# A change to a kernel

A Trainium2 kernel in raw Bass. Each change is traced through the code before it is run; then its result is given, and at the end why.

## The inputs

From the reference program:

~~~python
D_MODEL = 1024
BATCH = 1
SEQ = 512
DEPTH = 2
N_MIXERS = 2
SSM_GROUP = 16
SSM_GROUPS = D_MODEL // SSM_GROUP
SSM_STATE = 64
CONV_WIDTH = 3
FFN_HIDDEN = ((8 * D_MODEL + 3 * 256 - 1) // (3 * 256)) * 256
N_SSM_LAYERS = (DEPTH + 1) // 2
N_CONV_LAYERS = DEPTH // 2
RMS_EPS = 1e-6
DT_MIN = 1e-3
DT_MAX = 1e-1
N_ATTN_LAYERS = (DEPTH + 1) // 2
N_HGRN_LAYERS = DEPTH // 2
ATTN_HEAD_DIM = 64
ATTN_HEADS = D_MODEL // ATTN_HEAD_DIM
DILATED_PATTERNS = ((128, 1), (512, 4), (2048, 16))
N_GROUPS = len(DILATED_PATTERNS)
ROPE_THETA = 10000.0
HGRN_EXPAND = 128
HGRN_HEADS = D_MODEL // HGRN_EXPAND
HGRN_DK = HGRN_EXPAND
HGRN_DV = D_MODEL // HGRN_HEADS
HGRN_CHUNK = 64
D_FF = 4 * D_MODEL
LN_EPS = 1e-5
DEEPNORM_ALPHA = (2 * DEPTH) ** 0.25
DEEPNORM_BETA = (8 * DEPTH) ** -0.25
F32 = jnp.float32
_drawn_inputs = setup_inputs
def setup_inputs(seed=0):
    out = dict(first_inputs(seed))
    for name, value in second_inputs(seed + 1).items():
        if name != "x":
            out[name + "_2"] = value
    return out
def setup_inputs(seed=0):
    import zlib
    import numpy as np
    out = dict(_drawn_inputs(seed))
    spreads = {}
    factors = {'norm1_g': 4.498,
     'norm2_g': 6.319,
     'b_ada': 2.91,
     'ssm_a_re': 64.0,
     'ssm_a_im': 47.384,
     'ssm_log_step': 55.64,
     'ssm_b_re': 64.0,
     'ssm_b_im': 64.0,
     'ssm_c_re': 64.0,
     'ssm_c_im': 64.0,
     'final_g': 2.819,
     'hgrn_norm_g_2': 24.077,
     'lb_logits_2': 8.0}
    for name, (base, spread) in spreads.items():
        noise = np.random.default_rng([zlib.crc32(name.encode()), seed]).standard_normal(out[name].shape)
        drawn = base * np.exp(spread * noise) if base else spread * noise
        out[name] = __import__('jax').numpy.asarray(drawn.astype(out[name].dtype))
    for name, factor in factors.items():
        out[name] = (out[name] * factor).astype(out[name].dtype)
    return out
~~~

## The kernel

This version passes the check below. Parts that the changes do not touch are left out, as marked.

~~~python
import math
from contextlib import ExitStack
import numpy as np
from concourse import mybir
from concourse.alu_op_type import AluOpType as ALU
F32 = mybir.dt.float32
F32R = mybir.dt.float32r
BF16 = mybir.dt.bfloat16
I32 = mybir.dt.int32
ACT = mybir.ActivationFunctionType
AX = mybir.AxisListType
P = 128
D = 1024
T = 512
KT = D // P
HALF = 4 * 512
FFN0 = 2816
FFN1 = 4096
DFF_CHUNKS0 = (8, 8, 6)
# ... lines 20 to 23 left out
N_ADA = 24
NEG = -1.0e30
P_SSM = 0
P_FFN_A = P_SSM + 4
P_CONV = P_FFN_A + 17
P_CONVO = P_CONV + 8
P_FFN_B = P_CONVO + 2
P_ATTN = P_FFN_B + 17
P_ATTNO = P_ATTN + 24
P_FFN_C = P_ATTNO + 2
P_HGRN = P_FFN_C + 16
P_HGRNO = P_HGRN + 8
P_FFN_D = P_HGRNO + 2
N_PAIRS = P_FFN_D + 16
# ... lines 38 to 47 left out
def build(nc, debug, xT, xU, cT, adaw, bada, norms, s5a, s5bc, s5d, wstream, convw, lnp, hgn, lbl,
          rot, masks, hmask, consts, jsel, gsel, out, dbg=None):
    with ExitStack() as ctx:
# ... lines 51 to 55 left out
        X = sb("X", [P, KT, T])
        Gh = sb("Gh", [P, KT, T], F32R)
        Gl = sb("Gl", [P, KT, T], F32R)
        raw = sb("raw", [P, 2, HALF])
# ... lines 60 to 62 left out
        MODS = sb("MODS", [P, 96])
# ... lines 64 to 73 left out
        PS = ctx.enter_context(nc.psum_tensor("PS", [P, 8, 512], F32))
# ... lines 75 to 77 left out
        c_act = sb("c_act", [P, D], c=s5)
# ... lines 79 to 94 left out
        Et = sb("Et", [P, 2, 2, 9, 4, 16], c=s5)
# ... lines 96 to 100 left out
        Kf = sb("Kf", [P, 8, P], c=s5)
        u_s = sb("u_s", [P, 2, T], c=s5)
        U_s = sb("U_s", [P, 2, 8, NC_S5], c=s5)
# ... lines 104 to 115 left out
        tmp = sb("tmp", [P, 4, T])
        nv = sb("nv", [P, 3, T])
# ... lines 118 to 138 left out
        SS = sb("SS", [P, 7, P], c=hg)
# ... lines 140 to 142 left out
        adab = sb("adab", [P, 2, HALF], c=cv)
        c_act2 = sb("c_act2", [P, D], c=cv)
# ... lines 145 to 149 left out
        raw_in = [sem("raw_in0"), sem("raw_in1")]
        ada_used = sem("ada_used")
        ada2_in = [sem("ada2_in0"), sem("ada2_in1")]
        ada2_used, c2_in, c2_act = sem("ada2_used"), sem("c2_in"), sem("c2_act")
        split_h = sem("split_h")
        split_l = sem("split_l")
        acc_ready = sem("acc_ready")
        free_act = sem("free_act")
        free_dve = sem("free_dve")
# ... lines 159 to 161 left out
        nm_x = sem("nm_x")
        nm_sq = sem("nm_sq")
        nm_mm = sem("nm_mm")
        nm_xs = sem("nm_xs")
# ... lines 166 to 171 left out
        class Order:
            def __init__(self, eng, s):
                self.eng, self.s, self.n = eng, s, 0
            def step(self, ins):
                ins.then_inc(self.s, 1)
                self.n += 1
            def sync(self):
                self.eng.wait_ge(self.s, self.n)
# ... lines 180 to 182 left out
        s5_s = {n: sem("s5_" + n) for n in (
            "fir", "mods", "cact", "ab", "sel", "rn", "ru", "abu", "tab", "e", "f", "tr", "ftc", "kx", "kf", "inc",
            "xin", "inter", "yi", "y", "yv", "g", "gh", "gl", "u", "prm_a", "prm_v")}
# ... lines 186 to 195 left out
        HID = {"A": 0, "CV": 22, "B": 30, "C": 52, "D": 84}
        @block.sync
        def _(sp):
            for dst, src in ((cst[:, 0:3 * P], consts[:, :]), (c_act[:, :], cT), (S5A[:, :, :], s5a), (BC[:, :, :, :], s5bc),
                             (BM[:, :], hmask[:, 4 * P + T:4 * P + T + 64]), (NRM[:, :, :], norms),
                             (bada_s[:, :], bada[:, 0:48]), (S5D[:, :], s5d), (GS[:, :, :], gsel), (JS[:, :, :], jsel)):
                sp.dma_start(dst, src).then_inc(consts_in, 16)
            sp.dma_start(X[:, :, :], xT).then_inc(x_in, 16)
            for a in range(2):
                sp.dma_start(raw[:, a, :], adaw[a]).then_inc(raw_in[a], 16)
            sp.dma_start(XU[:, :, :], xU).then_inc(xu_in, 16)
            for a in range(2, N_ADA):
                sp.wait_ge(ada_used, a - 1)
                sp.dma_start(raw[:, a % 2, :], adaw[a]).then_inc(raw_in[a % 2], 16)
            for dst, src in ((LNP[:, :, :], lnp), (CW[:, :, :], convw), (HG[:, :], hgn), (LB[:, 0:2, :], lbl), (bada2[:, :], bada[:, 48:96])):
                sp.dma_start(dst, src).then_inc(late_in, 16)
            def load(p, widths, first=False):
                for h in range(2):
                    if first:
                        sp.wait_ge(ada_used, N_ADA - 1 + h)
                    else:
                        sp.wait_ge(split_l, 2 * p - 1 + h)
                    sp.dma_start(raw[:, h, 0:widths[h]], wstream[p][:, h * HALF:h * HALF + widths[h]]).then_inc(raw_in[h], 16)
# ... lines 219 to 253 stand in the diff
                    mm(PS[:, bank + 1, :], ones_d, nv[:, 0, :], start=True, stop=True).then_inc(nm_mean, 1)
            pe.wait_ge(consts_in, 160)
            norm_sums(0, 7, None)
# ... lines 257 to 298 left out
            for t in range(KT):
# ... lines 300 to 313 left out
                for g in range(8):
                    e, i = g // 4, g % 4
                    r = slice(64 * e, 64 * e + 64)
                    for c in range(2):
                        last = mm(PS[0:64, 5 + g // 4, (g % 4) * P:(g % 4) * P + P], Xin[r, c, i, 0:NC_S5],
                                  Et[r, b, c, 1:9, i, :], start=c == 0, stop=c == 1)
# ... lines 320 to 326 left out
            def wait_pair(p):
                pe.wait_ge(split_l, 2 * p + 2)
# ... lines 329 to 335 stand in the diff
                    if ready is not None and m == 0:
                        ready(k)
                    c0 = (k // 4) * HALF + (k % 4) * w + m * P
                    o = PS[:, 4 * s + m, :]
                    mm(o, Wh[:, s, c0:c0 + P], xl[:, k, :], start=k == 0, stop=False)
                    mm(o, Wl[:, s, c0:c0 + P], xh[:, k, :], start=False, stop=False)
                    last = mm(o, Wh[:, s, c0:c0 + P], xh[:, k, :], start=False, stop=k == kt - 1)
                    if k == kt - 1:
                        last.then_inc(acc_ready, 1 if m < nt - 1 else 5 - nt)
                if by_k:
                    for k in range(kt):
                        for m in range(nt):
                            one(k, m)
                else:
# ... lines 350 to 355 stand in the diff
                return lambda k: pe.wait_ge(hid_l, first + k + 1)
            def swiglu(p0, n, name):
                h0 = HID[name]
                p, done = p0, 0
                for ci, tiles in enumerate(DFF_CHUNKS0):
                    for j in range(tiles // 2):
                        first = ci == 0 and j == 0
# ... lines 363 to 372 stand in the diff
                        p = p0 + 4 * ci + j
# ... lines 374 to 398 stand in the diff
            for un in range(8):
                p = P_ATTN + 3 * un
                product(p, p % 2, KT, 4, Hh, Hl, by_k=un == 0, ready=after_norm(4) if un == 0 else None)
                product(p + 1, (p + 1) % 2, KT, 2, Hh, Hl)
# ... lines 403 to 414 left out
                pe.wait_ge(free_act, p2 + 1)
                pe.wait_ge(free_dve, p2 + 1)
# ... lines 417 to 441 left out
                for g in range(8):
# ... lines 443 to 450 left out
                    for j in range(6):
                        last = nc.tensor.transpose(PS[:, 4 + j // 4, (j % 4) * P:(j % 4) * P + P], Pr[:, j * P:(j + 1) * P], ident)
# ... lines 453 to 463 stand in the diff
                product(p, 0, KT, 4, Hh, Hl, by_k=un == 0, ready=after_norm(6) if un == 0 else None)
                wait_pair(p + 1)
# ... lines 466 to 475 left out
                for h in range(2):
# ... lines 477 to 484 left out
                    last.then_inc(hg_s["kt"], 1)
# ... lines 486 to 499 left out
                                          start=False, stop=c % 2 == 1, skip_group_check=True)
                    last.then_inc(hg_s["o"], 1)
# ... lines 502 to 518 stand in the diff
            def rsqrt_estimate(n):
                act.wait_ge(nm_v, n + 1)
                o.link(A(nv[:, 1, :], nv[:, 2, :], ACT.Ln))
                A(Rn[:, :], nv[:, 1, :], ACT.Exp, scale=-0.5).then_inc(nm_r0, 1)
            def split(p, widths):
                s = p % 2
                for h in range(2):
                    act.wait_ge(raw_in[h], 16 * (N_ADA // 2 + p + 1))
                    if h == 0 and p >= 2:
                        act.wait_ge(acc_ready, 4 * (p - 1))
                    nc.scalar.copy(Wh[:, s, h * HALF:h * HALF + widths[h]], raw[:, h, 0:widths[h]]).then_inc(split_h, 1)
            def ahead(p):
# ... lines 531 to 538 stand in the diff
                    if shift is None:
                        nc.scalar.copy(Hh[:, k, :], X[:, k, :]).then_inc(nm_h, 1)
# ... lines 541 to 543 left out
            A(c_act[:, :], c_act[:, :], ACT.Silu).then_inc(s5_s["cact"], 1)
# ... lines 545 to 558 left out
            for t in range(KT):
# ... lines 560 to 570 left out
                nc.scalar.copy(Gh[:, t, :], yg[:, :]).then_inc(s5_s["gh"], 1)
            act.wait_ge(s5_s["gl"], KT)
            act.wait_ge(s5_s["y"], KT)
            act.wait_ge(s5_s["mods"], 1)
            split(0, half_width(0))
            for j in range(4):
                p = P_SSM + j
# ... lines 578 to 581 left out
                    act.wait_ge(acc_ready, 4 * p + 3 + m)
                    A(tmp[:, m, :], PS[:, 4 * (p % 2) + 2 + m, :], ACT.Sigmoid).then_inc(hid_t, 1)
# ... lines 584 to 591 stand in the diff
                act.sem_inc(free_act, 1)
            def up_pair(p, func, g0, nt):
                ahead(p)
                for m in range(nt):
# ... lines 596 to 600 left out
                hc[0] += nt
                act_free(hc[0])
                for m in range(nt):
                    t = hc[1] + m
                    act.wait_ge(hid_f, 8 + t + 1)
                    nc.scalar.copy(Gh[:, g0 + m, :], tmp[:, t % 4, :]).then_inc(hid_h, 1)
                hc[1] += nt
            def down_pair(p):
                ahead(p)
                act.sem_inc(free_act, 1)
            def swiglu(p0):
                p = p0
                for tiles in DFF_CHUNKS0:
                    for j in range(tiles // 2):
                        up_pair(p, ACT.Silu, 2 * j, 2)
                        p += 1
                    for _ in range(2):
                        down_pair(p)
                        p += 1
# ... lines 620 to 626 stand in the diff
            A(LB[:, 2, :], LB[:, 2, :], ACT.Sigmoid).then_inc(lb_done, 1)
            for j in range(8):
                p = P_CONV + j
# ... lines 630 to 637 left out
                nc.scalar.copy(Gh[:, j, :], tmp[:, 3, :]).then_inc(hid_h, 1)
                hc[1] += 1
            for j in range(2):
                down_pair(P_CONVO + j)
            norm(3, lambda k: MODS[:, 72 + k:73 + k])
# ... lines 643 to 645 left out
            for un in range(8):
                p = P_ATTN + 3 * un
                for q in range(3):
                    ahead(p + q)
                    s = (p + q) % 2
                    if q == 2:
# ... lines 652 to 654 left out
                        act.sem_inc(free_act, 1)
                        continue
                    for m in range((4, 2)[q]):
# ... lines 658 to 661 left out
                        for a in range(4):
                            ins = nc.scalar.copy(swp[32 * a:32 * a + 32, :], PS[32 * (a ^ 1):32 * (a ^ 1) + 32, 4 * s + m, :])
                        ins.then_inc(at_s["swap"], 1)
                    act.wait_ge(at_s["swap"], nsw)
                    act.sem_inc(free_act, 1)
                for g in range(8):
# ... lines 668 to 672 left out
                    A(Pr[:, :], PS[:, b:b + 2, :].rearrange("p b n -> p (b n)")[:, 0:768], ACT.Exp, bias=sm[:, 0, g % 4:g % 4 + 1],
                      scale=0.125, accum_out=sm[:, 1, g % 4:g % 4 + 1]).then_inc(at_s["p"], 1)
# ... lines 675 to 681 left out
            def sq_relu(p0):
                for ci in range(4):
                    for j in range(4):
                        p = p0 + 4 * ci + j
                        if j < 2:
                            up_pair(p, ACT.Relu, 4 * j, 4)
                        else:
                            down_pair(p)
            sq_relu(P_FFN_C)
            norm(6, lambda k: LNP[:, 3, k:k + 1])
            for un in range(4):
# ... lines 693 to 698 left out
                for h in range(2):
# ... lines 700 to 705 left out
                    if h == 1:
                        act.wait_ge(hg_s["sg"], 3 * (g + 1))
                        act.sem_inc(free_act, 2)
                    act.wait_ge(hg_s["f"], g + 1)
                    A(tmp[:, 0, :], tmp[:, 1, :], ACT.Ln).then_inc(hg_s["ln"], 1)
# ... lines 711 to 715 left out
                    act.wait_ge(hg_s["kt"], g + 1)
# ... lines 717 to 721 left out
                    o.link(A(nv[:, 1, :], nv[:, 2, :], ACT.Ln))
                    A(Rn[:, :], nv[:, 1, :], ACT.Exp, scale=-0.5).then_inc(hg_s["r0"], 1)
                    act.wait_ge(hg_s["on"], g + 1)
                    nc.scalar.copy(Gh[:, g, :], tmp[:, 0, :]).then_inc(hg_s["gh"], 1)
            for j in range(2):
# ... lines 727 to 733 stand in the diff
        def _(dve):
            o = Order(dve, v_ord)
            V_ = nc.vector
            TT, TS, STT = V_.tensor_tensor, V_.tensor_scalar, V_.scalar_tensor_tensor
            link, step, sync = o.link, o.step, o.sync
            def low(p, widths):
                s = p % 2
                for h in range(2):
                    dve.wait_ge(split_h, 2 * p + h + 1)
                    w = slice(h * HALF, h * HALF + widths[h])
                    TT(Wl[:, s, w], raw[:, h, 0:widths[h]], Wh[:, s, w].bitcast(F32), ALU.subtract).then_inc(split_l, 1)
            def ahead(p):
                if p + 1 < N_PAIRS:
                    low(p + 1, half_width(p + 1))
            def newton(r, v, a, b):
                link(TT(a, r, r, ALU.mult))
                link(STT(b, a, -0.5, v, ALU.mult, ALU.mult))
# ... lines 751 to 756 stand in the diff
                link(TS(r, x, -87.0, 88.0, ALU.max, ALU.min))
                link(TS(q, r, 1.0 / math.log(2.0), 12582912.0, ALU.mult, ALU.add))
                link(TS(n, q, -12582912.0, None, ALU.add))
                link(STT(r, n, -0.693359375, r, ALU.mult, ALU.add))
                link(STT(r, n, 2.12194440e-4, r, ALU.mult, ALU.add))
# ... lines 762 to 768 left out
            lr, dt, li = pr[0], pr[1], S5A[:, 1, :]
            link(TS(lr, S5A[:, 0, :], -1e-4, None, ALU.min))
# ... lines 771 to 776 stand in the diff
            c1, c2 = 6.28125, 2 * math.pi - 6.28125
            c2h = float(np.float32(np.round(c2 * 2 ** 20) / 2 ** 20))
            link(STT(pr[6], pr[5], -c1, pr[4], ALU.mult, ALU.add))
            link(STT(pr[6], pr[5], -c2h, pr[6], ALU.mult, ALU.add))
# ... lines 781 to 786 stand in the diff
            link(TS(cos, pr[7], -2.0, 1.0, ALU.mult, ALU.add))
            ar, ai = AP_[:, 0, :, :], AP_[:, 1, :, :]
            step(V_.memset(ar[:, 0, :], 1.0))
            step(V_.memset(ai[:, 0, :], 0.0))
            step(TT(ar[:, 1, :], pr[3], cos, ALU.mult))
            link(TT(ai[:, 1, :], pr[3], sin, ALU.mult))
            def cmul(dr, di, xr, xi, yr, yi, t0, t1):
                step(TT(t0, xr, yr, ALU.mult))
                link(TT(t1, xi, yi, ALU.mult))
                link(TT(t0, t0, t1, ALU.subtract))
                step(TT(t1, xr, yi, ALU.mult))
                link(TT(di, xi, yr, ALU.mult))
                step(TT(di, di, t1, ALU.add))
                link(V_.tensor_copy(dr, t0))
# ... lines 801 to 804 left out
            link(V_.reciprocal(pr[17], pr[17]))
# ... lines 806 to 815 left out
            for lo, n in ((1, 1), (1, 2), (1, 4)):
                cmul(ar[:, n + 1:2 * n + 1, :], ai[:, n + 1:2 * n + 1, :], ar[:, 1:n + 1, :], ai[:, 1:n + 1, :],
# ... lines 818 to 823 stand in the diff
                src = (tw[:, 0, :], tw[:, 1, :]) if i <= 3 else (PW[:, 0, i - 4, :], PW[:, 1, i - 4, :])
                dst = (tw[:, 0, :], tw[:, 1, :]) if i < 2 else (PW[:, 0, max(i - 3, 0), :], PW[:, 1, max(i - 3, 0), :])
                if i == 3:
                    continue
# ... lines 828 to 839 left out
            link(TT(pr[12], pr[12], pr[12], ALU.mult))
# ... lines 841 to 876 stand in the diff
            link(STT(AB_f[:, 0, :], MODS[:, 8:16], 1.0, NRM[:, 0, :], ALU.add, ALU.mult))
            dve.sem_inc(s5_s["ab"], 1)
            dve.wait_ge(s5_s["sel"], 1)
            step(V_.tensor_copy(AB_U[:, :, :].rearrange("p g a -> p (g a)"), PS[:, 1, 0:P]))
            dve.wait_ge(s5_s["ru"], 1)
            link(V_.tensor_copy(RU[:, :], PS[:, 2, 0:NC_S5]))
            dve.sem_inc(s5_s["abu"], 1)
            dve.wait_ge(x_in, 16)
            dve.wait_ge(xu_in, 16)
            def s5_uf(t):
# ... lines 887 to 891 left out
                link(STT(u_s[:, b, :], X[:, t, :], AB_f[:, 0, t:t + 1], Rn[:, :], ALU.mult, ALU.mult))
# ... lines 893 to 897 left out
            def s5_kf(t):
# ... lines 899 to 901 left out
                for e in range(2):
                    r = slice(64 * e, 64 * e + 64)
                    ins = TT(Kf[r, :, 64 * e:64 * e + 64], PS[r, 3, :].rearrange("p (l n) -> p l n", l=8),
# ... lines 905 to 907 left out
                dve.sem_inc(s5_s["kf"], 1)
# ... lines 909 to 911 left out
            for t in range(KT):
# ... lines 913 to 935 left out
                dve.sem_inc(s5_s["xin"], 1)
# ... lines 937 to 944 left out
                STT(yv[:, :], u_s[:, b, :], S5D[:, t:t + 1], PS[:, 7, :], ALU.mult, ALU.add).then_inc(s5_s["yv"], 1)
                dve.wait_ge(s5_s["gh"], t + 1)
                TT(Gl[:, t, :], yg[:, :], Gh[:, t, :].bitcast(F32), ALU.subtract).then_inc(s5_s["gl"], 1)
            dve.wait_ge(ada_used, N_ADA)
            link(TT(MODS[:, 16:48], MODS[:, 16:48], bada_s[:, 16:48], ALU.add))
            link(STT(AM[:, 1, :], MODS[:, 32:40], 1.0, NRM[:, 1, :], ALU.add, ALU.mult))
            dve.sem_inc(s5_s["mods"], 1)
            low(0, half_width(0))
            for j in range(4):
                p = P_SSM + j
                ahead(p)
                for m in range(2):
                    t = 2 * j + m
                    dve.wait_ge(hid_t, t + 1)
# ... lines 959 to 973 stand in the diff
                    dve.wait_ge(nm_mm, 8 * n + 8)
                    STT(nv[:, 2, :], PS[:, bank, :], eps, nv[:, 0, :], ALU.add, ALU.add).then_inc(nm_v, 1)
                else:
                    dve.wait_ge(nm_mm, 8 * n + 8)
                    TS(nv[:, 2, :], PS[:, bank, :], eps, None, ALU.add).then_inc(nm_v, 1)
                dve.wait_ge(nm_r0, n + 1)
                newton(Rn[:, :], nv[:, 2, :], nv[:, 0, :], nv[:, 1, :])
                def scaled(k):
                    if ln is not None:
                        link(TT(tmp[:, k % 4, :], X[:, k, :], mu[:, :], ALU.subtract))
                        STT(tmp[:, k % 4, :], tmp[:, k % 4, :], gain(k), Rn[:, :], ALU.mult, ALU.mult).then_inc(nm_t, 1)
                    elif bias is None:
                        STT(X[:, k, :], X[:, k, :], gain(k), Rn[:, :], ALU.mult, ALU.mult).then_inc(nm_t, 1)
                    else:
                        STT(tmp[:, k % 4, :], X[:, k, :], gain(k), Rn[:, :], ALU.mult, ALU.mult).then_inc(nm_t, 1)
                def lowp(k):
                    hh = Hh[:, k, :].bitcast(F32)
                    if ln is not None:
                        dve.wait_ge(nm_t, 8 * (n - 1) + k + 1)
                        if last:
                            TS(X[:, k, :], tmp[:, k % 4, :], bias(k), None, ALU.add).then_inc(nm_l, 1)
# ... lines 995 to 997 left out
                        TT(Hl[:, k, :], X[:, k, :], hh, ALU.subtract).then_inc(nm_l, 1)
                    elif bias is None:
                        dve.wait_ge(nm_h, 8 * (n - 1) + k + 1)
                        TT(Hl[:, k, :], X[:, k, :], hh, ALU.subtract).then_inc(nm_l, 1)
                    else:
                        dve.wait_ge(nm_h, 8 * (n - 1) + k + 1)
                        STT(Hl[:, k, :], tmp[:, k % 4, :], bias(k), hh, ALU.add, ALU.subtract).then_inc(nm_l, 1)
# ... lines 1005 to 1010 left out
            def hidden_out(t, g):
                dve.wait_ge(hid_h, t + 1)
                TT(Gl[:, g, :], tmp[:, t % 4, :], Gh[:, g, :].bitcast(F32), ALU.subtract).then_inc(hid_l, 1)
            def ada2(a):
                dve.wait_ge(ada2_in[a % 2], 16 * (a // 2 + 1))
                for m in range(2):
                    w = adab[:, a % 2, m * D:(m + 1) * D]
                    ins = STT(w, w, 1.0, c_act2[:, :], ALU.mult, ALU.mult, accum_out=MODS[:, 48 + 2 * a + m:49 + 2 * a + m])
                    if m:
                        ins.then_inc(ada2_used, 1)
                    else:
                        step(ins)
            def up_swiglu(p, g0):
# ... lines 1024 to 1030 left out
                dve.sem_inc(free_dve, 1)
                for m in range(2):
# ... lines 1033 to 1046 stand in the diff
                for tiles in DFF_CHUNKS0:
                    for j in range(tiles // 2):
                        up_swiglu(p, 2 * j)
                        if P_FFN_A <= p < P_FFN_A + 12:
                            ada2(2 * (p - P_FFN_A))
# ... lines 1052 to 1068 stand in the diff
                        ahead(p)
                        for m in range(4):
                            t = hc[1] + m
                            dve.wait_ge(hid_t, hc[0] + m + 1)
                            TT(tmp[:, t % 4, :], tmp[:, t % 4, :], tmp[:, t % 4, :], ALU.mult).then_inc(hid_f, 1)
                        dve.sem_inc(free_dve, 1)
                        for m in range(4):
                            hidden_out(hc[1] + m, 4 * j + m)
# ... lines 1077 to 1087 stand in the diff
            for n, c0 in ((2, 56), (3, 80)):
                link(STT(AM[:, n, :], MODS[:, c0:c0 + 8], 1.0, NRM[:, n, :], ALU.add, ALU.mult))
            dve.sem_inc(s5_s["mods"], 1)
            norm(2, lambda k: AM[:, 2, k:k + 1], lambda k: MODS[:, 48 + k:49 + k], RMS_EPS)
            dve.wait_ge(late_in, 16 * 5)
            TT(LB[:, 2, :], LB[:, 1, :], LB[:, 0, :], ALU.subtract).then_inc(lb_diff, 1)
            link(V_.memset(CVb[:, 0:2], 0.0))
            for j in range(8):
                p = P_CONV + j
# ... lines 1097 to 1103 left out
                link(STT(tmp[:, 3, :], CVb[:, 1:T + 1], CW[:, 1, j:j + 1], tmp[:, 3, :], ALU.mult, ALU.add))
                link(STT(tmp[:, 3, :], CVb[:, 0:T], CW[:, 0, j:j + 1], tmp[:, 3, :], ALU.mult, ALU.add))
                TT(tmp[:, 3, :], tmp[:, 3, :], PS[:, 4 * s, :], ALU.mult).then_inc(hid_f, 1)
                dve.wait_ge(hid_f, 8 + t + 1)
                dve.sem_inc(free_dve, 1)
                dve.wait_ge(hid_h, t + 1)
                TT(Gl[:, j, :], tmp[:, 3, :], Gh[:, j, :].bitcast(F32), ALU.subtract).then_inc(hid_l, 1)
# ... lines 1111 to 1120 stand in the diff
            for un in range(8):
                p = P_ATTN + 3 * un
                for q in range(3):
                    ahead(p + q)
                    s = (p + q) % 2
                    if q == 2:
                        dve.sem_inc(free_dve, 1)
                        continue
# ... lines 1129 to 1137 left out
                    dve.sem_inc(free_dve, 1)
                def head_out(h):
# ... lines 1140 to 1142 left out
                    hi = Gh[rows, un, :].rearrange("p (n r) -> p r n", r=4)
                    link(V_.tensor_copy(hi, src))
                    TT(Gl[rows, un, :].rearrange("p (n r) -> p r n", r=4), src, hi.bitcast(F32), ALU.subtract).then_inc(at_s["otl"], 1)
                for g in range(8):
# ... lines 1147 to 1150 left out
                    link(V_.reduce_max(sm[:, 0, sl], PS[:, b:b + 2, :].rearrange("p b n -> p (b n)")[:, 0:768], AX.X))
# ... lines 1152 to 1154 left out
                    dve.wait_ge(at_s["p"], tot + 1)
                    link(V_.reciprocal(sm[:, 1, sl], sm[:, 1, sl]))
# ... lines 1157 to 1166 stand in the diff
            for un in range(4):
                p = P_HGRN + 2 * un
                ahead(p)
                ahead(p + 1)
                for h in range(2):
# ... lines 1172 to 1177 left out
                    dve.wait_ge(hg_s["ln"], g + 1)
                    V_.tensor_tensor_scan(tmp[:, 1, :], RST[:, :], tmp[:, 0, :], 0.0, ALU.mult, ALU.add).then_inc(hg_s["b"], 1)
# ... lines 1180 to 1190 left out
                    if h == 1:
                        dve.sem_inc(free_dve, 2)
                    dve.sem_inc(hg_s["ke"], 1)
# ... lines 1194 to 1196 left out
                    link(V_.tensor_copy(SS[:, 0, :], PS[:, 6, 0:P]))
                    for c in range(1, 7):
                        ins = STT(SS[:, c, :], SS[:, c - 1, :], tmp[:, 2, 64 * c + 63:64 * c + 64], PS[:, 6 + c % 2, (c // 2) * P:(c // 2) * P + P],
                                  ALU.mult, ALU.add)
                        if c < 6:
                            link(ins)
                        else:
                            ins.then_inc(hg_s["st"], 1)
                    dve.wait_ge(hg_s["ms"], g + 1)
                    TS(nv[:, 2, :], PS[:, 5, :], RMS_EPS, None, ALU.add).then_inc(hg_s["v2"], 1)
                    dve.wait_ge(hg_s["r0"], g + 1)
                    newton(Rn[:, :], nv[:, 2, :], nv[:, 0, :], nv[:, 1, :])
                    STT(tmp[:, 0, :], PS[:, 4, :], HG[:, g:g + 1], Rn[:, :], ALU.mult, ALU.mult).then_inc(hg_s["on"], 1)
# ... lines 1210 to 1219 stand in the diff
            g_ = nc.gpsimd
            n = [0]
            def link(ins):
                ins.then_inc(pord, 1)
# ... lines 1224 to 1226 left out
            pool.wait_ge(s5_s["tab"], 1)
            for t in range(KT):
# ... lines 1229 to 1250 left out
                link(TTg(Et[:, b, 0], etmp[:, 0], etmp[:, 1], ALU.subtract))
                link(TTg(etmp[:, 0], coef(0), mat(1), ALU.mult))
                link(TTg(etmp[:, 1], coef(1), mat(0), ALU.mult))
# ... lines 1254 to 1259 stand in the diff
           ffn_w_up_2, ffn_w_down_2):
    f = np.float32
# ... lines 1262 to 1268 left out
    a["cT"] = np.ascontiguousarray(np.broadcast_to(np.asarray(c), (P, D)))
    a["adaw"] = np.ascontiguousarray(np.asarray(w_ada).transpose(0, 2, 1).reshape(2 * N_ADA, 2, P, D).transpose(0, 2, 1, 3).reshape(2 * N_ADA, P, HALF))
# ... lines 1271 to 1284 left out
    def add(w, tiles=None, rows=slice(None)):
        k = w.shape[0] // P
        n = w.shape[1]
        w = w.reshape(k, P, n).transpose(1, 0, 2)
        blk = np.zeros((P, 2, HALF), f)
        blk[:, 0, :4 * n] = w[:, 0:4].reshape(P, -1)
        blk[:, 1, :(k - 4) * n] = w[:, 4:].reshape(P, -1)
        pairs.append(blk.reshape(P, 2 * HALF))
# ... lines 1293 to 1295 left out
    def swiglu(wi, wd):
        h = 0
        for tiles in DFF_CHUNKS0:
            for j in range(tiles // 2):
                c0 = h + 256 * j
                add(np.concatenate([wi[:, c0:c0 + 256], wi[:, FFN0 + c0:FFN0 + c0 + 256]], 1))
            for d_ in range(2):
                add(wd[h:h + tiles * P, 512 * d_:512 * d_ + 512])
            h += tiles * P
# ... lines 1305 to 1318 left out
    def sq_relu(wu, wd):
        for ci in range(4):
            for j in range(2):
                add(wu[:, 1024 * ci + 512 * j:1024 * ci + 512 * j + 512])
            for j in range(2):
                add(wd[1024 * ci:1024 * ci + 1024, 512 * j:512 * j + 512])
# ... lines 1325 to 1386 left out
~~~

## The check

Each version is built for the chip and then run in the instruction-level simulator with its race detector on. The run must end, and the outputs must be finite and agree with the reference within bounds. A version can fail by a data race, a semaphore race, a deadlock, NaN or inf, wrong values, a read of memory that it has not written, or a refusal by the build. The simulator fills memory that was never written with NaN and refuses most reads of bytes that still belong to an earlier tile.

## Change 1, to the kernel above

~~~diff
--- before.py
+++ after.py
@@ -219,35 +219,24 @@
             load(0, half_width(0), True)
             for p in range(1, N_PAIRS):
                 if p == P_ATTN + 2:
-                    sp.wait_ge(nm_x, 4)
+                    sp.wait_ge(nm_x, 8 * 4)
                     for dst, src in ((ROT[:, :, :], rot[:, :, :]), (MK0[:, :, :], masks[:, 0:4 * 512].rearrange("p (r k) -> p r k", r=4)),
                                      (MK1[:, :], masks[:, 4 * 512:4 * 512 + 256]), (identb[:, :], masks[:, 4 * 512 + 256:4 * 512 + 384])):
                         sp.dma_start(dst, src).then_inc(late_in, 16)
                 if p == P_HGRN + 2:
-                    sp.wait_ge(nm_x, 6)
+                    sp.wait_ge(nm_x, 8 * 6)
                     for dst, src in ((HM[:, :, :], hmask[:, 0:4 * P].rearrange("p (r k) -> p r k", r=4)), (RST[:, :], hmask[:, 4 * P:4 * P + T])):
                         sp.dma_start(dst, src).then_inc(late_in, 16)
                 load(p, half_width(p))
-                if p == P_SSM + 3:
-                    sp.dma_start(c_act2[:, :], cT).then_inc(c2_in, 16)
-                if P_FFN_A <= p < P_FFN_A + 12:
-                    for a in (2 * (p - P_FFN_A), 2 * (p - P_FFN_A) + 1):
-                        if a >= 2:
-                            sp.wait_ge(ada2_used, a - 1)
-                        sp.dma_start(adab[:, a % 2, :], adaw[N_ADA + a]).then_inc(ada2_in[a % 2], 16)
             sp.wait_ge(nm_l, 8 * 8)
             sp.dma_start(out, X[:, :, :]).then_inc(out_done, 16)
-            if debug:
-                pass
             sp.wait_ge(out_done, 16)
         @block.tensor
         def _(pe):
             mm = nc.tensor.matmul
-            def norm_sums(n, bank, ln):
-                if n > 0:
-                    pass
-                for k in range(KT):
-                    pe.wait_ge(nm_sq, 8 * (n - 0) + k + 1)
+            def norm_sums(n, bank, ln, ks=None):
+                for k in range(KT) if ks is None else ks:
+                    pe.wait_ge(nm_sq, 8 * n + k + 1)
                     mm(PS[:, bank, :], ones_d, sq[:, k % 2, :], start=k == 0, stop=k == KT - 1).then_inc(nm_mm, 1)
                 if ln is not None:
                     pe.wait_ge(nm_xs, ln + 1)
@@ -329,7 +318,7 @@
                 if not isinstance(p, int) or p >= 2:
                     pe.wait_ge(free_act, p - 1)
                     pe.wait_ge(free_dve, p - 1)
-            def product(p, s, kt, nt, xh, xl, by_k=False, ready=None):
+            def product(p, s, kt, nt, xh, xl, by_k=False, ready=None, between=None):
                 wait_pair(p)
                 w = nt * P
                 def one(k, m):
@@ -350,6 +339,8 @@
                     for m in range(nt):
                         for k in range(kt):
                             one(k, m)
+                        if between is not None:
+                            between(m)
             def after_norm(n):
                 return lambda k: pe.wait_ge(nm_l, 8 * (n - 1) + k + 1)
             def after_hidden(first):
@@ -363,10 +354,13 @@
                         product(p, p % 2, KT, 4, Hh, Hl, by_k=first, ready=after_norm(n) if first else None)
                         p += 1
                     for d in range(2):
-                        product(p, p % 2, tiles, 4, Gh, Gl, by_k=d == 0, ready=after_hidden(h0 + done) if d == 0 else None)
+                        if d == 1 and ci == 2:
+                            last_product(p, n + 1, tiles, DOWN)
+                        else:
+                            product(p, p % 2, tiles, 4, Gh, Gl, by_k=d == 0, ready=after_hidden(h0 + done) if d == 0 else None)
                         p += 1
                     done += tiles
-            def sq_relu(p0, n, name):
+            def sq_relu(p0, n, name, ln):
                 h0 = HID[name]
                 for ci in range(4):
                     for j in range(4):
@@ -374,25 +368,31 @@
                         first = ci == 0 and j == 0
                         if j < 2:
                             product(p, j % 2, KT, 4, Hh, Hl, by_k=first, ready=after_norm(n) if first else None)
+                        elif j == 3 and ci == 3:
+                            last_product(p, n + 1, KT, DOWN, ln)
                         else:
                             product(p, j % 2, KT, 4, Gh, Gl, by_k=j == 2, ready=after_hidden(h0 + 8 * ci) if j == 2 else None)
-            def stats_after(p, n, ln=None):
-                pe.wait_ge(free_act, p)
-                pe.wait_ge(free_dve, p)
-                norm_sums(n, 4 * ((p + 1) % 2), ln)
-            for j in range(4):
+            def last_product(p, n, kt, done, ln=None):
+                bank = 4 * ((p + 1) % 2)
+                def sums(m):
+                    if m == 1:
+                        pe.wait_ge(free_act, p)
+                        pe.wait_ge(free_dve, p)
+                    if m in done:
+                        norm_sums(n, bank, None, done[m])
+                product(p, p % 2, kt, 4, Gh, Gl, between=sums)
+                norm_sums(n, bank, ln, range(max(max(r) for r in done.values()) + 1, KT))
+            DOWN = {1: range(0, 2), 2: range(2, 4), 3: range(4, 6)}
+            for j in range(3):
                 product(P_SSM + j, j % 2, KT, 4, Gh, Gl, by_k=j == 0,
                         ready=(lambda k: pe.wait_ge(s5_s["gl"], k + 1)) if j == 0 else None)
-            stats_after(P_FFN_A - 1, 1)
+            last_product(P_SSM + 3, 1, KT, {3: range(0, 6)})
             swiglu(P_FFN_A, 1, "A")
-            stats_after(P_CONV - 1, 2)
             for j in range(8):
                 product(P_CONV + j, (P_CONV + j) % 2, KT, 3, Hh, Hl, by_k=j == 0, ready=after_norm(2) if j == 0 else None)
-            for j in range(2):
-                product(P_CONVO + j, (P_CONVO + j) % 2, KT, 4, Gh, Gl, by_k=j == 0, ready=after_hidden(HID["CV"]) if j == 0 else None)
-            stats_after(P_FFN_B - 1, 3)
+            product(P_CONVO, P_CONVO % 2, KT, 4, Gh, Gl, by_k=True, ready=after_hidden(HID["CV"]))
+            last_product(P_CONVO + 1, 3, KT, DOWN)
             swiglu(P_FFN_B, 3, "B")
-            stats_after(P_ATTN - 1, 4)
             def tokens(x, k, r, perm):
                 return x[:, k, r * P:(r + 1) * P] if not perm else x[:, k, :].rearrange("p (n r) -> p r n", r=4)[:, r, :]
             pe.wait_ge(late_in, 16 * 9)
@@ -453,11 +453,9 @@
                     last.then_inc(at_s["pt"], 1)
                 outputs(7)
                 pe.wait_ge(at_s["otl"], 2 * (un + 1))
-            for j in range(2):
-                product(P_ATTNO + j, (P_ATTNO + j) % 2, KT, 4, Gh, Gl)
-            stats_after(P_FFN_C - 1, 5, 0)
-            sq_relu(P_FFN_C, 5, "C")
-            stats_after(P_HGRN - 1, 6, 1)
+            product(P_ATTNO, P_ATTNO % 2, KT, 4, Gh, Gl)
+            last_product(P_ATTNO + 1, 5, KT, DOWN, 0)
+            sq_relu(P_FFN_C, 5, "C", 1)
             pe.wait_ge(late_in, 16 * 11)
             for un in range(4):
                 p = P_HGRN + 2 * un
@@ -502,17 +500,17 @@
                     pe.wait_ge(hg_s["sq"], g + 1)
                     mm(PS[:, 5, :], ones_h, sq[:, 0, :], start=True, stop=True).then_inc(hg_s["ms"], 1)
                     pe.wait_ge(hg_s["gl"], g + 1)
-            for j in range(2):
-                product(P_HGRNO + j, (P_HGRNO + j) % 2, KT, 4, Gh, Gl)
-            stats_after(P_FFN_D - 1, 7, 2)
-            sq_relu(P_FFN_D, 7, "D")
-            stats_after(N_PAIRS - 1, 8, 3)
+            product(P_HGRNO, P_HGRNO % 2, KT, 4, Gh, Gl)
+            last_product(P_HGRNO + 1, 7, KT, DOWN, 2)
+            sq_relu(P_FFN_D, 7, "D", 3)
         @block.scalar
         def _(act):
             o = Order(act, a_ord)
             A = nc.scalar.activation
             def squares(n):
                 for k in range(KT):
+                    if n:
+                        act.wait_ge(nm_x, 8 * (n - 1) + k + 1)
                     if 8 * n + k >= 2:
                         act.wait_ge(nm_mm, 8 * n + k - 1)
                     A(sq[:, k % 2, :], X[:, k, :], ACT.Square).then_inc(nm_sq, 1)
@@ -531,8 +529,9 @@
                 if p + 1 < N_PAIRS:
                     split(p + 1, half_width(p + 1))
             def norm(n, shift=None):
-                act.wait_ge(nm_x, n)
                 squares(n)
+                if n == 2:
+                    act.wait_ge(s5_s["mods"], 2)
                 rsqrt_estimate(n)
                 for k in range(KT):
                     act.wait_ge(nm_t, 8 * (n - 1) + k + 1)
@@ -584,8 +583,6 @@
                 act.wait_ge(hid_t, 2 * j + 2)
                 act.sem_inc(free_act, 1)
             norm(1, lambda k: MODS[:, 24 + k:25 + k])
-            def hidden(t, bank, func, g, part="swiglu"):
-                pass
             hc = [8, 0]
             def act_free(n_hid_t):
                 act.wait_ge(hid_t, n_hid_t)
@@ -620,7 +617,6 @@
             act.wait_ge(c2_in, 16)
             A(c_act2[:, :], c_act2[:, :], ACT.Silu).then_inc(c2_act, 1)
             swiglu(P_FFN_A)
-            act.wait_ge(s5_s["mods"], 2)
             norm(2, lambda k: MODS[:, 48 + k:49 + k])
             act.wait_ge(lb_diff, 1)
             o.link(A(LB[:, 3, :], LB[:, 2, :], ACT.Sigmoid, scale=-1.0))
@@ -727,7 +723,6 @@
                 down_pair(P_HGRNO + j)
             norm(7, lambda k: LNP[:, 5, k:k + 1])
             sq_relu(P_FFN_D)
-            act.wait_ge(nm_x, 8)
             squares(8)
             rsqrt_estimate(8)
         @block.vector
@@ -751,6 +746,15 @@
                 link(STT(r, b, 1.5, r, ALU.add, ALU.mult))
             dve.wait_ge(consts_in, 160)
             pr = [prm[:, i, :] for i in range(24)]
+            def ada(a):
+                dve.wait_ge(raw_in[a % 2], 16 * (a // 2 + 1))
+                for m in range(2):
+                    w = raw[:, a % 2, m * D:(m + 1) * D]
+                    ins = STT(w, w, 1.0, c_act[:, :], ALU.mult, ALU.mult, accum_out=MODS[:, 2 * a + m:2 * a + m + 1])
+                    if m:
+                        ins.then_inc(ada_used, 1)
+                    else:
+                        step(ins)
             def exp_acc(dst, x):
                 n, r, q, m = pr[12], pr[13], pr[14], pr[15]
                 link(TS(m, x, -87.3, None, ALU.is_ge))
@@ -771,6 +775,8 @@
             exp_acc(dt, S5A[:, 2, :])
             link(TT(pr[2], lr, dt, ALU.mult))
             exp_acc(pr[3], pr[2])
+            dve.wait_ge(s5_s["cact"], 1)
+            ada(0)
             link(TT(pr[4], li, dt, ALU.mult))
             link(TS(pr[5], pr[4], 1.0 / (2 * math.pi), 12582912.0, ALU.mult, ALU.add))
             link(TS(pr[5], pr[5], -12582912.0, None, ALU.add))
@@ -781,6 +787,7 @@
             link(STT(pr[6], pr[5], -(c2 - c2h), pr[6], ALU.mult, ALU.add))
             link(TS(pr[6], pr[6], 3.1415925, -3.1415925, ALU.min, ALU.max))
             TS(pr[9], pr[6], 1.0, None, ALU.mult).then_inc(s5_s["prm_v"], 1)
+            ada(1)
             dve.wait_ge(s5_s["prm_a"], 2)
             sin, cos = pr[10], pr[7]
             link(TT(pr[7], pr[11], pr[11], ALU.mult))
@@ -818,6 +825,9 @@
                      rep(ar[:, n, :], n), rep(ai[:, n, :], n), prm[:, 12:12 + n, :], prm[:, 16:16 + n, :])
             cmul(QP[:, 0, 1:8, :], QP[:, 1, 1:8, :], ar[:, 1:8, :], ai[:, 1:8, :], rep(QP[:, 0, 0, :], 7), rep(QP[:, 1, 0, :], 7),
                  etmp[:, 0, 0:7, 0:2, :].rearrange("p m a h -> p m (a h)"), etmp[:, 1, 0:7, 0:2, :].rearrange("p m a h -> p m (a h)"))
+            dve.sem_inc(s5_s["tab"], 1)
+            ada(2)
+            ada(3)
             step(V_.tensor_copy(tw[:, 0, :], cos))
             link(V_.tensor_copy(tw[:, 1, :], sin))
             for i in range(9):
@@ -841,36 +851,27 @@
             link(V_.tensor_copy(RHO[:, :, :], pr[12].rearrange("p (i o) -> p i o", o=1).broadcast_to([P, 32, NC_S5])))
             step(V_.memset(RHO[:, :, 0:1], 0.0))
             step(V_.memset(CS[:, 0, :, 0:1], 1.0))
-            step(V_.memset(Kf[:, :, :], 0.0))
             step(V_.memset(Xin[:, :, :, 0:1], 0.0))
             link(V_.memset(CS[:, 1, :, 0:1], 0.0))
             for k in range(6):
                 n = 1 << k
                 def bc(x):
                     return x.rearrange("p (i o) -> p i o", o=1).broadcast_to([P, 32, n])
-                t0 = Et[:, :, :, :, :, :].rearrange("p a b c d e -> p (a b c d e)")[:, 0:32 * n].rearrange("p (i c) -> p i c", i=32)
-                t1 = Et[:, :, :, :, :, :].rearrange("p a b c d e -> p (a b c d e)")[:, 1024:1024 + 32 * n].rearrange("p (i c) -> p i c", i=32)
+                t0 = Kf[:, :, :].rearrange("p a b -> p (a b)")[:, 0:32 * n].rearrange("p (i c) -> p i c", i=32)
+                t1 = U_s[:, :, :, :].rearrange("p a b c -> p (a b c)")[:, 0:32 * n].rearrange("p (i c) -> p i c", i=32)
                 cmul(CS[:, 0, :, n:2 * n], CS[:, 1, :, n:2 * n], CS[:, 0, :, 0:n], CS[:, 1, :, 0:n],
                      bc(PW[:, 0, k, :]), bc(PW[:, 1, k, :]), t0, t1)
-            dve.sem_inc(s5_s["tab"], 1)
+                if k in (1, 3):
+                    ada(4 + k // 2)
+            step(V_.memset(Kf[:, :, :], 0.0))
             dve.wait_ge(nm_mm, 8)
             TS(yg[:, :], PS[:, 7, :], RMS_EPS, None, ALU.add).then_inc(nm_v, 1)
             dve.wait_ge(nm_r0, 1)
             link(TT(yv[:, :], u_s[:, 0, :], u_s[:, 0, :], ALU.mult))
             link(STT(yv[:, :], yv[:, :], -0.5, yg[:, :], ALU.mult, ALU.mult))
             STT(Rn[:, :], yv[:, :], 1.5, u_s[:, 0, :], ALU.add, ALU.mult).then_inc(s5_s["rn"], 1)
-            def ada(a):
-                dve.wait_ge(raw_in[a % 2], 16 * (a // 2 + 1))
-                for m in range(2):
-                    w = raw[:, a % 2, m * D:(m + 1) * D]
-                    ins = STT(w, w, 1.0, c_act[:, :], ALU.mult, ALU.mult, accum_out=MODS[:, 2 * a + m:2 * a + m + 1])
-                    if m:
-                        ins.then_inc(ada_used, 1)
-                    else:
-                        step(ins)
-            dve.wait_ge(s5_s["cact"], 1)
-            for a in range(8):
-                ada(a)
+            ada(6)
+            ada(7)
             dve.wait_ge(ada_used, 8)
             link(TT(MODS[:, 0:16], MODS[:, 0:16], bada_s[:, 0:16], ALU.add))
             step(V_.tensor_copy(AB_f[:, 1, :], MODS[:, 0:8]))
@@ -959,15 +960,11 @@
                     v = PS[:, 4 * (p % 2) + m, :]
                     STT(tmp[:, 2 + m, :], v, MODS[:, 16 + t:17 + t], tmp[:, m, :], ALU.mult, ALU.mult).then_inc(hid_f, 1)
                     dve.wait_ge(hid_f, t + 1)
-                    step(TT(X[:, t, :], X[:, t, :], tmp[:, 2 + m, :], ALU.add))
+                    TT(X[:, t, :], X[:, t, :], tmp[:, 2 + m, :], ALU.add).then_inc(nm_x, 1)
                 dve.sem_inc(free_dve, 1)
-            sync()
-            dve.sem_inc(nm_x, 1)
             def norm(n, gain, bias, eps, ln=None, last=False):
                 bank = 4 * ((LAST[n] + 1) % 2)
                 if ln is not None:
-                    xs = X[:, :, :].rearrange("p k t -> p t k")
-                    V_.tensor_reduce(nv[:, 0, :], xs, AX.X, ALU.add).then_inc(nm_xs, 1)
                     dve.wait_ge(nm_mean, ln + 1)
                     link(V_.tensor_copy(mu[:, :], PS[:, bank + 1, :]))
                     link(STT(nv[:, 0, :], mu[:, :], -1.0, mu[:, :], ALU.mult, ALU.mult))
@@ -1033,14 +1030,30 @@
                     hidden_out(hc[1] + m, g0 + m)
                 hc[0] += 2
                 hc[1] += 2
-            def down(p, m0, add):
+            def down(p, m0, add, final=None, ln=False):
                 ahead(p)
                 for m in range(4):
                     dve.wait_ge(acc_ready, 4 * p + m + 1)
-                    step(add(m0 + m, PS[:, 4 * (p % 2) + m, :]))
-                sync()
+                    ins = add(m0 + m, PS[:, 4 * (p % 2) + m, :])
+                    if final is None:
+                        step(ins)
+                        continue
+                    ins.then_inc(nm_x, 1)
+                    k = m0 + m
+                    if ln and k:
+                        dve.wait_ge(nm_x, 8 * (final - 1) + k + 1)
+                        sync()
+                        ins = TT(nv[:, 0, :], X[:, 0, :] if k == 1 else nv[:, 0, :], X[:, k, :], ALU.add)
+                        if k < KT - 1:
+                            step(ins)
+                        else:
+                            ins.then_inc(nm_xs, 1)
+                if final is None:
+                    sync()
+                else:
+                    dve.wait_ge(nm_x, 8 * (final - 1) + m0 + 4)
                 dve.sem_inc(free_dve, 1)
-            def swiglu(p0, g2):
+            def swiglu(p0, g2, n):
                 p = p0
                 if p0 == P_FFN_A:
                     dve.wait_ge(c2_act, 1)
@@ -1052,17 +1065,17 @@
                             ada2(2 * (p - P_FFN_A) + 1)
                         p += 1
                     for d in range(2):
-                        down(p, 4 * d, lambda k, ps: STT(X[:, k, :], ps, MODS[:, g2 + k:g2 + k + 1], X[:, k, :], ALU.mult, ALU.add))
+                        down(p, 4 * d, lambda k, ps: STT(X[:, k, :], ps, MODS[:, g2 + k:g2 + k + 1], X[:, k, :], ALU.mult, ALU.add),
+                             n if tiles == DFF_CHUNKS0[2] else None)
                         if P_FFN_A <= p < P_FFN_A + 12:
                             ada2(2 * (p - P_FFN_A))
                             ada2(2 * (p - P_FFN_A) + 1)
                         p += 1
-                dve.sem_inc(nm_x, 1)
             def deepnorm(first):
                 if first:
                     return lambda k, ps: STT(X[:, k, :], X[:, k, :], ALPHA, ps, ALU.mult, ALU.add)
                 return lambda k, ps: TT(X[:, k, :], X[:, k, :], ps, ALU.add)
-            def sq_relu(p0):
+            def sq_relu(p0, n):
                 for ci in range(4):
                     for j in range(2):
                         p = p0 + 4 * ci + j
@@ -1077,11 +1090,10 @@
                         hc[0] += 4
                         hc[1] += 4
                     for d in range(2):
-                        down(p0 + 4 * ci + 2 + d, 4 * d, deepnorm(ci == 0))
-                dve.sem_inc(nm_x, 1)
+                        down(p0 + 4 * ci + 2 + d, 4 * d, deepnorm(ci == 0), n if ci == 3 else None, True)
             LAST = {1: P_FFN_A - 1, 2: P_CONV - 1, 3: P_FFN_B - 1, 4: P_ATTN - 1, 5: P_FFN_C - 1, 6: P_HGRN - 1, 7: P_FFN_D - 1, 8: N_PAIRS - 1}
             norm(1, lambda k: AM[:, 1, k:k + 1], lambda k: MODS[:, 24 + k:25 + k], RMS_EPS)
-            swiglu(P_FFN_A, 40)
+            swiglu(P_FFN_A, 40, 2)
             dve.wait_ge(late_in, 16 * 5)
             dve.wait_ge(ada2_used, N_ADA)
             link(TT(MODS[:, 48:96], MODS[:, 48:96], bada2[:, :], ALU.add))
@@ -1111,10 +1123,9 @@
                 hc[0] += 1
                 hc[1] += 1
             for j in range(2):
-                down(P_CONVO + j, 4 * j, lambda k, ps: STT(X[:, k, :], ps, MODS[:, 64 + k:65 + k], X[:, k, :], ALU.mult, ALU.add))
-            dve.sem_inc(nm_x, 1)
+                down(P_CONVO + j, 4 * j, lambda k, ps: STT(X[:, k, :], ps, MODS[:, 64 + k:65 + k], X[:, k, :], ALU.mult, ALU.add), 3)
             norm(3, lambda k: AM[:, 3, k:k + 1], lambda k: MODS[:, 72 + k:73 + k], RMS_EPS)
-            swiglu(P_FFN_B, 88)
+            swiglu(P_FFN_B, 88, 4)
             norm(4, lambda k: NRM[:, 4, k:k + 1], None, RMS_EPS)
             nsw = 0
             dve.wait_ge(late_in, 16 * 9)
@@ -1157,10 +1168,9 @@
                     TS(Pr[:, :], Pr[:, :], sm[:, 1, sl], None, ALU.mult).then_inc(at_s["pn"], 1)
                 head_out(1)
             for j in range(2):
-                down(P_ATTNO + j, 4 * j, deepnorm(True))
-            dve.sem_inc(nm_x, 1)
+                down(P_ATTNO + j, 4 * j, deepnorm(True), 5, True)
             norm(5, lambda k: LNP[:, 0, k:k + 1], lambda k: LNP[:, 1, k:k + 1], LN_EPS, ln=0)
-            sq_relu(P_FFN_C)
+            sq_relu(P_FFN_C, 6)
             norm(6, lambda k: LNP[:, 2, k:k + 1], lambda k: LNP[:, 3, k:k + 1], LN_EPS, ln=1)
             dve.wait_ge(late_in, 16 * 11)
             dve.wait_ge(lb_done, 1)
@@ -1210,10 +1220,9 @@
                     dve.wait_ge(hg_s["gh"], g + 1)
                     TT(Gl[:, g, :], tmp[:, 0, :], Gh[:, g, :].bitcast(F32), ALU.subtract).then_inc(hg_s["gl"], 1)
             for j in range(2):
-                down(P_HGRNO + j, 4 * j, deepnorm(True))
-            dve.sem_inc(nm_x, 1)
+                down(P_HGRNO + j, 4 * j, deepnorm(True), 7, True)
             norm(7, lambda k: LNP[:, 4, k:k + 1], lambda k: LNP[:, 5, k:k + 1], LN_EPS, ln=2)
-            sq_relu(P_FFN_D)
+            sq_relu(P_FFN_D, 8)
             norm(8, lambda k: LNP[:, 6, k:k + 1], lambda k: LNP[:, 7, k:k + 1], LN_EPS, ln=3, last=True)
         @block.gpsimd
         def _(pool):
@@ -1254,6 +1263,12 @@
                 link(TTg(etmp[:, 0], etmp[:, 0], etmp[:, 1], ALU.add))
                 link(g_.tensor_scalar(Et[:, b, 1], etmp[:, 0], -1.0, None, ALU.mult))
                 pool.sem_inc(s5_s["e"], 1)
+            pool.wait_ge(split_l, 4)
+            pool.dma_start(c_act2[:, :], cT).then_inc(c2_in, 16)
+            for a in range(N_ADA):
+                if a >= 2:
+                    pool.wait_ge(ada2_used, a - 1)
+                pool.dma_start(adab[:, a % 2, :], adaw[N_ADA + a]).then_inc(ada2_in[a % 2], 16)
 def layout(x, c, norm1_g, norm2_g, w_ada, b_ada, ssm_a_re, ssm_a_im, ssm_log_step, ssm_b_re, ssm_b_im, ssm_c_re, ssm_c_im,
            ssm_d, ssm_w_out, conv_w_in, conv_w, conv_w_out, w_ffn_in, w_ffn_out, final_g, attn_w_in_2, attn_w_out_2,
            hgrn_w_in_2, hgrn_w_out_2, hgrn_norm_g_2, lb_logits_2, ln_mix_g_2, ln_mix_b_2, ln_ffn_g_2, ln_ffn_b_2,
~~~

### Trace

1. Hunks in order.
   - SP: the two late waits on `nm_x` become 32 and 48. The `c_act2` and `adab` DMAs leave this queue.
   - PE: `norm_sums` takes a `ks` range and `product` takes a `between` hook. `last_product` replaces `stats_after` for norms 1 to 8.
   - ACT: `squares(n)` waits on `nm_x` per tile. The `mods` wait moves inside `norm(2)`. The empty `hidden` goes.
   - DVE: `ada` is defined early and `ada(0..7)` are spread through the table work. `s5_s["tab"]` is raised before the `tw`/`PW`/`CS` work. The CS scratch moves from `Et` to `Kf` and `U_s`, and the `Kf` memset moves after it.
   - DVE: X adds raise `nm_x` per tile. The `tensor_reduce` becomes running adds into `nv[:, 0, :]`.
   - Pool: after the Et loop it waits `split_l` 4 and issues `c_act2` and 24 `adab` DMAs.

2. Do the `nm_x` counts agree? Norm 1 gets one increment per t, eight in all. Norm 2 comes from `n if tiles == DFF_CHUNKS0[2]`; the tuple is (8, 8, 6), so only the third chunk matches, and d=0 and d=1 give 4+4. CONVO gives 8 for norm 3, FFN_B 8 for norm 4 (32), ATTNO 8 (40), FFN_C at ci=3 8 (48), HGRNO 8 (56) and FFN_D 8 (64). ACT waits 8(n-1)+k+1, which is 1..8 for n=1 and 57..64 for n=8. SP's 32 and 48 are the ends of FFN_B and FFN_C, the old points. Only DVE raises `nm_x`.

3. Pair numbers: CONV 21, CONVO 29, FFN_B 31, ATTN 48, ATTNO 72, FFN_C 74, HGRN 90, HGRNO 98, FFN_D 100, N_PAIRS 116. The old slot `j % 2` with j=3 is 1, and `p % 2` at 89 and 115 is also 1. `last_product` uses bank 4*((p+1)%2), and DVE reads `4 * ((LAST[n] + 1) % 2)` with LAST[n] = p. They agree.

4. Can `last_product` deadlock? Take p=20, n=2, kt=6.
   - After m=0 and m=1, acc_ready reaches 82. PE then waits free_act and free_dve at 20, meaning pairs 0..19 are released. ACT's `down_pair(19)` and DVE's `down(19)` need acc_ready of at most 80, already met.
   - PE sums k=0,1. X[0] and X[1] come from pair 19. ACT reaches `squares(2)` after `down_pair(20)`, whose split(21) needs acc_ready 80 and raw loaded. SP's load(21) needs split_l 41 and 42, raised by low(20) inside `ahead(19)`. All are met.
   - After m=2: k=2,3, again from pair 19. After m=3: k=4,5, needing acc_ready 81 and 82, raised earlier. Then `range(6, 8)` needs 83 and 84, also raised.
   - The sq ring wait nm_mm 8n+k-1 holds ACT two tiles behind PE, and no other engine needs ACT for anything before those sums. No cycle.

5. Norm 1: `{3: range(0, 6)}`, p=3. ACT reaches norm 1 only after its sigmoids on acc_ready 15 and 16. The hook runs after m=3's matmuls, so 16 has been raised. X 0..5 come from pairs 0..2, and X 6 and 7 follow from pair 3. This drains.

6. Does the interleaving spoil PSUM accumulation? The norm group sits in bank 0 or 4, and its start clears that bank only, while the product writes the other four banks. The Trainium skill's PSUM page puts the zero region at the bank times the quadrants written, so the open group survives. The stat bank belonged to pair p-1, whose readers are released by the free waits at m==1. The mean goes to bank+1 in the same half. The next product writes that half only after `after_norm`, which follows DVE's reads there.

7. Running sums. k=0 adds nothing. k=1 waits nm_x 8(final-1)+2, then `sync()`, then writes X0+X1 to nv0. k=2 syncs on that step and adds X2. k=3 is a step, and k=4 in the next `down` syncs on it. k=7 raises nm_xs. PE's mean matmul waits nm_xs ln+1, and DVE rewrites nv0 only after nm_mean. By name, ACT touches only nv1 and nv2 of `nv` in the printed lines; the lines where views are made are left out, so nv0 is likely closed. All operands are SBUF fp32, legal on DVE. free_dve follows a wait for the fourth add of the `down`, so the PSUM reads are complete.

8. X between engines: ACT squares X[k] after its own add. DVE's next write of that X[k] is in or after the norm, past nm_mm 8n+8, which follows all squares. Norm 4 rewrites X in place only after the same wait. The removed `sync()` after the SSM loop is covered: nm_mm 16 follows nm_sq, which follows nm_x 8.

9. Early `ada`. `cact` is raised by ACT's Silu on c_act, printed before ACT's lines 545 to 558, where the prm_v work presumably sits. Does ACT need something from DVE first? Lines 541 to 543 are left out, but they must hold the rest of `norm` and leave little room. raw_in[a%2] at 16*(a//2+1) for a=0..7 and SP's ada_used a-1 are kept in order: a=2 needs 1 from ada(0). Calls are 0, 1, 2, 3, then 4 (k=1) and 5 (k=3), then 6 and 7. All eight occur before the wait on ada_used 8. c_act is live throughout.

10. Early `tab`. Pool then writes Et and etmp while DVE continues. The last instruction of the QP `cmul` is a `link`, so DVE's use of etmp and its writes of AP_ and QP are complete. CS scratch no longer touches Et. Sizes: Kf holds 8*128 = 1024, and t0 at k=5 needs 32*32 = 1024. U_s holds 16*NC_S5; CS fills to 64 columns, so NC_S5 is 64 and U_s holds 1024, an exact fit. The last CS `cmul` ends linked before the Kf memset, and later Kf writes come after several links. A U_s fill from normalised data needs Rn or AB_U, both later than this.

11. Does Pool read anything DVE writes after `tab`, or does the `for i in range(9)` body use etmp? Lines 828 to 839 and 1229 to 1250 are left out. Printed names there include tw, PW, RHO, CS, Xin, Kf, U_s and pr[12], while Pool's `coef` and `mat` fit the power tables and BC/QP. This stays open, with no printed conflict.

12. Pool DMAs into the cv region, which overlays s5. Is split_l 4 late enough? low(0) follows the whole S5 loop and the bada_s reads on DVE. low(1) waits split_h 4, raised by ACT's split(1), after ACT's waits on `gl` 8 and `y` 8; `y` covers PE's s5 reads. Pool's own Et work is earlier in its queue and linked. The pairs that follow use tmp, X, MODS and PSUM among others, and no tensor of s5. Slot reuse: DMA a=2 waits ada2_used 1, which is ada2(0), and a=23 waits 22, covering ada2(21). Each slot has its own semaphore. DVE consumes all 24 in 12 pairs before nm_x reaches 32, so ROT and the masks cannot collide.

13. ACT's `mods` 2 wait after `squares(2)`: DVE raises it before norm 2, depending only on late_in and ada2_used. It closes.

14. Weighing: every counter and bank closes on printed lines. The riskiest new access is Pool's work under the earlier `tab`, closed for Et by the move to `Kf` and `U_s`, with unseen lines leaving some doubt. Next is the overlay write of `c_act2`, closed by `pool.wait_ge(split_l, 4)`. The forecast is that the version passes.

Verdict before the run: it passes the check (chance of passing: 83 in 100).

### Result

The version passed the check.

## Why change 1 passed

A near version deadlocked:

~~~text
DeadlockException: Deadlock detected!
simulate(): machine quiescent with 42 timeline(s) still parked — deadlock:
  core 0 I-15122: parked on SemWait { wait: SyncWait { sync_type: semaphore, id: 131, ant_name: Some("s5_mods"), wait_mode: sem_ge_imm, wait_value: Some(2), wait_reg: None }, receive_overhead_ns: 4 }
  core 0 I-18566: parked on SemWait { wait: SyncWait { sync_type: semaphore, id: 114, ant_name: Some("acc_ready"), wait_mode: sem_ge_imm, wait_value: Some(83), wait_reg: None }, receive_overhead_ns: 7 }
[cut]
~~~

From that version to this one:

~~~diff
--- before.py
+++ after.py
@@ -531,4 +531,6 @@
             def norm(n, shift=None):
                 squares(n)
+                if n == 2:
+                    act.wait_ge(s5_s["mods"], 2)
                 rsqrt_estimate(n)
                 for k in range(KT):
@@ -616,5 +618,4 @@
             A(c_act2[:, :], c_act2[:, :], ACT.Silu).then_inc(c2_act, 1)
             swiglu(P_FFN_A)
-            act.wait_ge(s5_s["mods"], 2)
             norm(2, lambda k: MODS[:, 48 + k:49 + k])
             act.wait_ge(lb_diff, 1)
~~~

The easiest place to break is the last FFN pair before norm 2, p = 20. `last_product` now interleaves the norm sums with the product, so PE needs ACT's squares before it can finish the pair. After m = 1 PE sums k = 0, 1 under `pe.wait_ge(nm_sq, 8 * n + k + 1)`, that is 17 and 18, and only then starts m = 2, whose last matmul raises `acc_ready` to 83.

In the near version ACT waited `s5_s["mods"]` at 2 before `norm(2, ...)`, so before any square. DVE raises that value only after `swiglu(P_FFN_A, 40, 2)`, which ends in `down(20)`, waiting for 83 and 84. So ACT waited for DVE, DVE for PE and PE for ACT. The message shows two sides: parks on `s5_mods` at 2 (I-15122) and on `acc_ready` at 83 (I-18566). The `nm_sq` park is likely in the part cut off.

Here `squares(n)` comes first and `if n == 2: act.wait_ge(s5_s["mods"], 2)` follows. The squares need only `nm_x` and `nm_mm`; the MODS shift is read later. In the kernel before the change, `stats_after` ran the sums after the whole product, so the early wait was harmless. The deciding rule comes from the code and the message: an engine runs its waits in program order, so a wait must not stand before work its own setter needs.

The trace in hindsight. The forecast was right. Step 4 decided it: it walked p = 20 with 80, 82 and the 41/42 loads correctly. Step 13 is false in "depending only on late_in and ada2_used": DVE's increment also follows `down(20)`, which needs `acc_ready` 83 and 84, the very edge that deadlocked the near version. So the moved line was closed without its reason. Step 4 is also false in "holds ACT two tiles behind PE": the wait `8 * n + k - 1` lets ACT run up to two tiles ahead of PE. Steps 9 and 11 rested on left-out lines, step 9 with a guess about 541 to 543. The pass settles the open `tab` doubt of step 11 for the simulator only; on a chip it is not run.

To carry over. When norm sums are interleaved into the product that feeds them, check every wait that stands before the squares on ACT: none may depend on an increment that DVE issues only after that product's remaining tiles.
